# A change to a kernel

A Trainium2 kernel in raw Bass. Each change is traced through the code before it is run; then its result is given, and at the end why.

## The inputs

From the reference program:

~~~python
D_MODEL = 1024
BATCH = 1
SEQ = 512
DEPTH = 2
DEC_BATCH = 8
DEC_SEQ = 1
PAST_LEN = 2048
PAGE_SIZE = 128
N_A_LAYERS = DEPTH // 2
N_B_LAYERS = DEPTH - N_A_LAYERS
H_A = 4
DK_A = D_MODEL // 2 // H_A
DV_A = D_MODEL // H_A
QK_A = H_A * DK_A
VW_A = H_A * DV_A
GATE_RANK = 16
GATE_TAU = 16.0
GLA_CHUNK = 32
IN_A = 2 * QK_A + 2 * VW_A + GATE_RANK
H_B = 8
DH_B = D_MODEL // (2 * H_B)
DV_B = 2 * DH_B
KW_B = H_B * 2 * DH_B
VW_B = H_B * DV_B
Q_BLOCK = 128
N_EXPERTS = 16
N_GROUPS = 4
EXPERTS_PER_GROUP = N_EXPERTS // N_GROUPS
TOP_K = 2
D_FF_EXPERT = D_MODEL // 2
DEEPNORM_ALPHA = (2.0 * DEPTH) ** 0.25
DEEPNORM_BETA = (8.0 * DEPTH) ** -0.25
LN_EPS = 1e-5
RMS_EPS = 1e-6
NEG_BIG = -1e30
kernel_name = 'yoco_gla_diffattn_grouped_moe_step'
~~~

The reference program's inputs, by name, type and shape:

~~~text
x_prompt: float32 [1, 512, 1024]
x_sample: float32 [8, 1, 1024]
c_prompt: float32 [1, 1024]
c_sample: float32 [8, 1024]
state_gla: float32 [1, 8, 4, 128, 256]
cache_k: float32 [160, 128, 8, 128]
cache_v: float32 [160, 128, 8, 128]
page_table: int32 [8, 16]
w_ada: float32 [2, 1024, 6144]
b_ada: float32 [2, 6144]
ln_mix_g: float32 [2, 1024]
ln_mix_b: float32 [2, 1024]
ln_ffn_g: float32 [2, 1024]
ln_ffn_b: float32 [2, 1024]
w_in_a: float32 [1, 1024, 3088]
w_gate_up_a: float32 [1, 16, 512]
b_gate_a: float32 [1, 512]
gn_a: float32 [1, 256]
w_o_a: float32 [1, 1024, 1024]
w_ada_kv: float32 [1024, 2048]
b_ada_kv: float32 [2048]
w_kv: float32 [1024, 2048]
w_q_b: float32 [1, 1024, 1024]
lam_q1: float32 [1, 64]
lam_k1: float32 [1, 64]
lam_q2: float32 [1, 64]
lam_k2: float32 [1, 64]
subln_b: float32 [1, 128]
w_o_b: float32 [1, 1024, 1024]
w_router: float32 [1024, 16]
b_router: float32 [16]
w_exp_gate: float32 [2, 16, 1024, 512]
w_exp_up: float32 [2, 16, 1024, 512]
w_exp_down: float32 [2, 16, 512, 1024]
~~~

## The kernel

This version passes the check below. Parts that the changes do not touch are left out, as marked.

~~~python
import math
from contextlib import ExitStack, nullcontext
import numpy as np
import concourse.bass as bass
from concourse import mybir
F32 = mybir.dt.float32
I32 = mybir.dt.int32
ALU = mybir.AluOpType
ACT = mybir.ActivationFunctionType
AX = mybir.AxisListType
P = 128
D = 1024
KT = D // P
SEQ, NS = 512, 8
TOK = SEQ + NS
TILES = [(i, P) for i in range(SEQ // P)] + [(SEQ // P, NS)]
NTT = len(TILES)
PAST, PAGE = 2048, 128
PAGES = PAST // PAGE
HA, DKA, DVA, CH = 4, 128, 256, 32
HB, DHB, DVB = 8, 64, 128
NE, NG, EPG, FF = 16, 4, 4, 512
DEPTH = 2
ALPHA = (2.0 * DEPTH) ** 0.25
LN_EPS, RMS_EPS, NEG = 1e-5, 1e-6, -1e30
LAM_INIT = 0.8 - 0.6 * math.exp(-0.3 * 1)
# ... lines 27 to 33 stand in the diff
def m_semaphore(nc, name):
    s = nc.alloc_semaphore(name=name)
    held.append(s)
    return nullcontext(s)
def free_semaphores(nc):
    nc.all_engine_barrier()
    nc.clear_and_free_semaphores(list(held))
    held.clear()
    nc.all_engine_barrier()
class Mem:
    pass
def rows_of(ap3, i, n):
    return ap3[0:n, i, :]
def allocate(nc, ctx):
# ... lines 48 to 62 left out
    m.idx = sb("idx", [P, SLOT_TILES], I32)
    m.texp = sb("texp", [1, SLOT_TILES + 1], I32)
    m.full = sb("full", [1, SLOT_TILES], I32)
    m.small = sb("small", [P, 512])
    m.W = sb("arena_w", [P, 24576])
    m.R = sb("arena_r", [P, 9984])
    m.ps = [ctx.enter_context(nc.psum_tensor(f"ps{i}", [P, 512], F32)) for i in range(8)]
    m.psd = lambda n: m.ps[n]
    m.modD = nc.dram_tensor("mod_rows", (NVEC, NS + 1, D), F32).ap()
    m.xmD = nc.dram_tensor("xm_rows", (TOK, D), F32).ap()
# ... lines 73 to 85 left out
def wait(eng, sem, value):
    if not isinstance(value, int) or value > 0:
        eng.wait_ge(sem, value)
# ... lines 89 to 92 left out
def stage_constants(nc, ctx, m):
    s_z = ctx.enter_context(m_semaphore(nc, "const_filled"))
    s_id = ctx.enter_context(m_semaphore(nc, "ident_ok"))
    with nc.Block() as block:
        @block.gpsimd
        def _(g):
# ... lines 99 to 103 left out
            nc.gpsimd.affine_select(out=m.ident[:, :], in_=m.ident[:, :], compare_op=ALU.not_equal, fill=1.0,
                                    base=0, pattern=[[-1, P]], channel_multiplier=1).then_inc(s_id, 1)
# ... lines 106 to 117 left out
def stage_ada(nc, ctx, m, a):
    sem = lambda n: ctx.enter_context(m_semaphore(nc, n))
    c_in, ct_ps, ct_ok = sem("ada_c_in"), sem("ada_ct_ps"), sem("ada_ct_ok")
    w_in = [sem(f"ada_w_in{u}") for u in range(2)]
    b_in = [sem(f"ada_b_in{u}") for u in range(2)]
    mm, ev, copied, summed = (sem(f"ada_{n}") for n in ("mm", "ev", "copied", "summed"))
# ... lines 124 to 135 left out
    with nc.Block() as block:
        @block.sync
        def _(sp):
            sp.dma_start(crow[0:NS, :], a["c_sample"]).then_inc(c_in, 16)
            sp.dma_start(m.R[NS:NS + 1, 0:D], a["c_prompt"]).then_inc(c_in, 16)
            def load(src, i, u, n2):
                sp.dma_start(w[u], pw[src][bass.ds(2 * i + u, 1)].rearrange("a p k n -> p (a k) n")).then_inc(w_in[u], 16)
                sp.dma_start(brow[u], pb[src][bass.ds(2 * i + u, 1)].to_broadcast([NS + 1, D])).then_inc(b_in[u], 16)
            for src, v0, pairs in parts:
# ... lines 145 to 148 left out
                def body(i):
                    for u in range(2):
                        sp.wait_ge(mm, 2 * i + (v0 + u - 1))
                        sp.wait_ge(ev, 2 * i + (v0 + u - 1))
# ... lines 153 to 161 left out
        def _(pe):
# ... lines 163 to 169 left out
            def body(i, v0):
                for u in range(2):
                    pe.wait_ge(w_in[u], 16 * i + 8 * v0 + 16)
                    for n in range(2):
                        last = sample_parts(nc, m, m.ps[n], ct, w[u][:, :, n * 512:(n + 1) * 512])
                    last.then_inc(mm, 1)
                    pe.wait_ge(copied, 2 * i + (v0 + u + 1))
                    if not (v0 == 0 and u == 0 and isinstance(i, int) and i == 0):
                        pe.wait_ge(ev, 2 * i + (v0 + u))
# ... lines 179 to 192 left out
        def _(v):
# ... lines 194 to 197 left out
            def body(i, v0):
                for u in range(2):
# ... lines 200 to 206 left out
                    last.then_inc(ev, 1)
# ... lines 208 to 214 left out
        def _(s):
            def copy(v):
                s.wait_ge(mm, v + 1)
# ... lines 218 to 222 left out
            def store(v, u):
                s.wait_ge(ev, v + 1)
                s.dma_start(m.modD[bass.ds(v, 1)].rearrange("a b n -> (a b) n"), out[u]).then_inc(st[u], 16)
# ... lines 226 to 237 left out
def stage_modulate(nc, ctx, m, name, vec, nvec, have=0, load_x=None, keep_rows=False, ahead=()):
    sem = lambda n: ctx.enter_context(m_semaphore(nc, f"{name}_{n}"))
    mod_in, gate_in, x_in, xm_ok, tr, cp = (sem(n) for n in ("mod_in", "gate_in", "x_in", "xm_ok", "transposed", "copied"))
    rows_out = [sem(f"rows_out{u}") for u in range(2)]
    xm = [m.R[:, u * D:(u + 1) * D] for u in range(2)]
    with nc.Block() as block:
        @block.sync
        def _(sp):
            if not have:
                modulation_rows(sp, m, vec, 0, 2, mod_in)
            if load_x is not None:
                sp.dma_start(m.x[:, 0:NTT - 1, :], load_x[0].rearrange("b (i p) n -> p (b i) n", p=P)).then_inc(x_in, 16)
                sp.dma_start(m.x[0:NS, NTT - 1, :], load_x[1].rearrange("b s n -> (b s) n")).then_inc(x_in, 16)
# ... lines 251 to 263 left out
        def _(v):
            if not have:
                v.wait_ge(mod_in, 32)
            if load_x is not None:
                v.wait_ge(x_in, 32)
# ... lines 269 to 297 left out
def stage_gla_project(nc, ctx, m, a, ahead):
    sem = lambda n: ctx.enter_context(m_semaphore(nc, f"glap_{n}"))
    w_in = [loaded for _, _, loaded in ahead]
# ... lines 301 to 316 left out
    with nc.Block() as block:
        @block.sync
        def _(sp):
            for c in range(6):
                if c >= 2:
# ... lines 322 to 325 left out
                    sp.dma_start(m.wr[c % 2], w_src[:, :, c * 512:(c + 1) * 512]).then_inc(w_in[c % 2], 16)
# ... lines 327 to 332 left out
        def _(pe):
            for c in range(2):
                pe.wait_ge(w_in[c], 16)
# ... lines 336 to 359 left out
            for c in range(4):
                pe.wait_ge(w_in[c % 2], 16 * (c // 2 + 2))
# ... lines 362 to 401 left out
        def _(v):
            v.wait_ge(gd_mm, 1)
            nc.vector.tensor_copy(gd[:, 0:SEQ], m.ps[0][0:16, :])
            nc.vector.tensor_copy(gd[:, SEQ:TOK], m.ps[1][0:16, 0:NS]).then_inc(gd_ev, 1)
# ... lines 406 to 421 left out
def stage_gla_prompt(nc, ctx, m, a):
    sem = lambda n: ctx.enter_context(m_semaphore(nc, f"gla_{n}"))
    fill_ok, tab_ok, zero_ok = sem("fill_ok"), sem("tab_ok"), sem("zero_ok")
    dif_ok, exp_ok, fac_ok, kl_tr, kl_ok, at_mm, at_ok, ds_mm, s_ok, o_mm, o_ev, s_out = (
        sem(n) for n in ("dif_ok", "exp_ok", "fac_ok", "kl_tr", "kl_ok", "at_mm", "at_ok", "ds_mm", "s_ok", "o_mm",
                         "o_ev", "s_out"))
# ... lines 428 to 431 left out
    def take(*shape):
        v = view(m.R, off[0], *shape)
        off[0] += int(np.prod(shape))
        return v
# ... lines 436 to 439 left out
    S = [view(m.W, u * D, HA, DVA) for u in range(2)]
# ... lines 441 to 446 left out
    def odd_even(t):
        pairs = t.rearrange("p h (a b t) -> p h a b t", b=2, t=CH)
        return pairs[:, :, :, 0, :], pairs[:, :, :, 1, :]
    with nc.Block() as block:
        @block.gpsimd
        def _(g):
# ... lines 453 to 456 left out
            nc.gpsimd.affine_select(out=tri, in_=tri, compare_op=ALU.is_ge, fill=0.0, base=0, pattern=[[1, P]],
                                    channel_multiplier=-1).then_inc(tab_ok, 1)
        @block.vector
        def _(v):
            V = nc.vector
            def differences(i):
# ... lines 463 to 480 left out
                V.tensor_tensor(dlast[u], cum[u][:, :, P - 1:P].to_broadcast([P, HA, P]), cum[u], ALU.subtract).then_inc(dif_ok, 1)
            def products(i):
# ... lines 483 to 491 left out
                for n, y in enumerate((k, q)):
                    half = halves(L2[u])[:, :, n, :]
                    V.tensor_tensor(half, halves(y)[:, :, n, :], half, ALU.mult)
                V.tensor_tensor(QE[u], q, QE[u], ALU.mult).then_inc(fac_ok, 1)
            def scores(i):
                v.wait_ge(at_mm, i + 1)
                wait(v, o_mm, i - 1)
                V.tensor_tensor(ats[i % 2], at_ps[i % 2], tri.unsqueeze(1).to_broadcast([P, HA, P]), ALU.mult).then_inc(at_ok, 1)
            def state(i):
                v.wait_ge(ds_mm, i + 1)
                for h in range(HA):
                    new, ds = S[(i + 1) % 2][:, h, :], m.ps[4 + h // 2][:, (h % 2) * DVA:(h % 2 + 1) * DVA]
# ... lines 504 to 614 left out
        def _(sp):
            most = 2 * MIN_PAIRS * P
            sp.dma_start(m.yD[most:SLOTS, :].rearrange("(t p) n -> p t n", p=P),
                         m.lnr[:, 0:1, :].to_broadcast([P, (SLOTS - most) // P, D])).then_inc(y_fill, 16)
# ... lines 619 to 622 left out
def stage_gla_sample(nc, ctx, m, a):
    sem = lambda n: ctx.enter_context(m_semaphore(nc, f"glas_{n}"))
    st_in = [sem(f"st_in{n}") for n in range(NS // 2)]
    eg_ok, sel_ok, dg_ok, vb_mm, s_ok, o_mm, o_out, qs_ok = (sem(n) for n in
# ... lines 627 to 634 left out
    with nc.Block() as block:
# ... lines 636 to 645 left out
        def _(g):
            nc.gpsimd.memset(sel, 0.0).then_inc(sel_ok, 1)
            g.wait_ge(sel_ok, 1)
            nc.gpsimd.affine_select(out=sel.rearrange("r (b n) -> r b n", n=P), in_=sel.rearrange("r (b n) -> r b n", n=P),
                                    compare_op=ALU.not_equal, fill=1.0, base=0, pattern=[[-1, NS], [0, P]],
                                    channel_multiplier=1).then_inc(dg_ok, 1)
# ... lines 652 to 655 left out
        def _(v):
            nc.vector.memset(qsel, 0.0)
            v.drain()
            nc.vector.tensor_copy(qsel[:, :, 0:NS * NS:NS + 1], m.q[:, :, SEQ:TOK]).then_inc(qs_ok, 1)
# ... lines 660 to 695 left out
def stage_mix_output(nc, ctx, m, name, groups, gain, gate_r, factor, w_o, next_vec):
    sem = lambda n: ctx.enter_context(m_semaphore(nc, f"{name}_{n}"))
    gn_in, w_in, eps_ok, sq_ok, sd_ok, row_ok, tr, cp, mm, ev, sh_mm, sh_cp = (sem(n) for n in
# ... lines 699 to 708 left out
    with nc.Block() as block:
        @block.sync
        def _(sp):
            sp.dma_start(gn, gain.partition_broadcast(P)).then_inc(gn_in, 16)
            sp.dma_start(w, w_o.rearrange("(p k) n -> p k n", k=KT)).then_inc(w_in, 16)
# ... lines 714 to 746 left out
        def _(v):
# ... lines 748 to 753 left out
            def squares(n):
# ... lines 755 to 757 left out
                nc.vector.tensor_reduce(out=ss[0:r, i, :], in_=sq[n % 2][0:r, :].rearrange("p (g w) -> p g w", g=groups),
                                        axis=AX.X, op=ALU.add).then_inc(sq_ok, 1)
# ... lines 760 to 773 left out
            for n, (i, r) in enumerate(order):
                v.wait_ge(mm, n + 1)
                banks = (6, 7) if n == 0 else (4, 5) if n % 2 else (6, 7)
                ln.mixed(v, i, r, [m.ps[b] for b in banks]).then_inc(ev, 1)
# ... lines 778 to 782 left out
        def _(pe):
# ... lines 784 to 792 left out
            def project(n):
                i, r = order[n]
                pe.wait_ge(cp, n + 1)
                wait(pe, ev, n - 1)
# ... lines 797 to 800 left out
                last.then_inc(mm, 1)
            transpose(0)
            transpose(1)
            pe.wait_ge(w_in, 16)
# ... lines 805 to 812 left out
            last.then_inc(mm, 1)
# ... lines 814 to 817 left out
class LayerNorm:
    def __init__(self, nc, ctx, m, name):
        sem = lambda n: ctx.enter_context(m_semaphore(nc, f"{name}_ln_{n}"))
# ... lines 821 to 823 left out
        self.tiles = self.sds = self.scales = self.offsets = 0
    def mixed(self, v, i, r, halves):
        nc, m = self.nc, self.m
        for n in range(2):
            c = slice(n * 512, (n + 1) * 512)
# ... lines 829 to 831 left out
    def stats(self, v, i, r):
# ... lines 833 to 841 left out
        self.tiles += 1
        v.wait_ge(self.sd_ok, self.tiles)
# ... lines 844 to 855 left out
        g.wait_ge(self.gained, self.offsets)
        nc.gpsimd.tensor_tensor(m.x[0:r, i, :], m.x[0:r, i, :], m.lnr[0:r, 1, :], ALU.add).then_inc(self.done, 1)
    def scalar(self, s, i, r):
        nc, m = self.nc, self.m
        self.sds += 1
        s.wait_ge(self.var_ok, self.sds)
        nc.scalar.activation(m.rs[0:r, 0, i:i + 1], m.mv[0:r, i, 1:2], ACT.Sqrt, bias=m.small[0:r, 501:502]).then_inc(self.sd_ok, 1)
        s.wait_ge(self.bias_ok, self.sds)
        nc.scalar.activation(m.x[0:r, i, :], m.x[0:r, i, :], ACT.Identity, scale=m.rs[0:r, 0, i:i + 1],
                             bias=m.rs[0:r, 1, i:i + 1]).then_inc(self.scaled, 1)
def expert_weights(nc, ctx, m, l, a):
    return [(n, [view(m.W, (2 * j + u) * 4096, k, 4096 // k) for u in range(2)], a[f"w_exp_{n}"][l],
# ... lines 868 to 883 stand in the diff
        v = view(m.R, off[0], *shape)
        off[0] += int(np.prod(shape))
        return v
    wr, br = take(KT, 32), take(1, NE)[:, 0, :]
    shares = take(1, SEQ + 32)[:, 0, :]
    before = take(NTT + 1, NE)
    L, E, O1, O2, T, RK = (take(NTT, NE) for _ in range(6))
    GS, GM = take(NTT, NG), take(NTT, NG)
    A1, A2, A3 = (take(NTT, 1)[:, :, 0] for _ in range(3))
    G3 = take(NTT, NG)
    valid = take(NTT, 1)[:, :, 0]
    tri = take(1, P)[:, 0, :]
    w16, w4 = take(1, NE)[:, 0, :], take(1, NG)[:, 0, :]
    nt, start, end, zero16 = (take(1, NE)[:, 0, :] for _ in range(4))
# ... lines 898 to 904 stand in the diff
    slot, row = take(2, NTT), take(1, NJ)[:, 0, :]
    reached, token_at, row_hot = take(NJ, SLOT_TILES + 1), take(NJ, SLOT_TILES), take(NJ, P)
    t_e = [P, NTT, NE]
    with nc.Block() as block:
        @block.sync
        def _(sp):
            sp.dma_start(wr[:, :, 0:NE], a["w_router"].rearrange("(p k) n -> p k n", k=KT)).then_inc(w_in, 16)
# ... lines 912 to 919 stand in the diff
            nc.gpsimd.memset(tri, 1.0).then_inc(tri_ok, 1)
            nc.gpsimd.memset(valid, 0.0).then_inc(tri_ok, 1)
            g.wait_ge(tri_ok, 2)
            nc.gpsimd.affine_select(out=tri, in_=tri, compare_op=ALU.is_gt, fill=0.0, base=0, pattern=[[1, P]],
                                    channel_multiplier=-1).then_inc(tab, 1)
            nc.gpsimd.memset(valid[:, 0:NTT - 1], 1.0).then_inc(tab, 1)
# ... lines 926 to 931 stand in the diff
            nc.gpsimd.iota(tile0, pattern=[[P, SLOT_TILES + 1]], base=0, channel_multiplier=0,
                           allow_small_or_imprecise_dtypes=True).then_inc(tab, 1)
            nc.gpsimd.iota(row0, pattern=[[1, P]], base=-P, channel_multiplier=0, allow_small_or_imprecise_dtypes=True).then_inc(tab, 1)
        @block.tensor
        def _(pe):
            pe.wait_ge(w_in, 32)
            pe.wait_ge(wz_ok, 1)
            for k in range(KT):
                g = k % 4
                for bank, t0, n in ((m.ps[0], 0, SEQ), (m.ps[1], SEQ, 32)):
                    last = nc.tensor.matmul(bank[32 * g:32 * g + 32, 0:n], wr[:, k, :], m.xt[:, k, t0:t0 + n],
                                            start=(k < 4), stop=(k >= 4), tile_position=(0, 32 * g))
            last.then_inc(sh_mm, 1)
            pe.wait_ge(sh_cp, 2)
            for i, r in TILES:
                last = nc.tensor.matmul(m.ps[2][0:r, i * NE:(i + 1) * NE], shares[:, i * P:i * P + r], m.fold[:, 0:NE],
# ... lines 948 to 954 stand in the diff
            last = nc.tensor.matmul(m.ps[5][:, 0:NE], m.ones[:, :], before[:, NTT, :], start=True, stop=True)
            last.then_inc(rk_mm, 1)
            for j in range(NJ):
                pe.wait_ge(hot_ok, j + 1)
                last = nc.tensor.matmul(m.ps[4][:, 0:SLOT_TILES], row_hot[:, j, :], token_at[:, j, :],
                                        start=(j == 0), stop=(j == NJ - 1))
            last.then_inc(idx_mm, 1)
        @block.scalar
        def _(s):
            s.wait_ge(sh_mm, 1)
            nc.scalar.copy(shares[:, 0:SEQ], m.ps[0][:, :]).then_inc(sh_cp, 1)
            s.wait_ge(ev, 1)
            nc.scalar.activation(E, L, ACT.Exp).then_inc(ex_ok, 1)
        @block.vector
        def _(v):
            V = nc.vector
            def tt(out, x, y, op):
                last = V.tensor_tensor(out, x, y, op)
                v.drain()
                return last
            def bc(x):
                return x.unsqueeze(2).to_broadcast([P, NTT, x.shape[-1] if False else NE])
            V.memset(wr[:, :, NE:32], 0.0).then_inc(wz_ok, 1)
# ... lines 978 to 981 left out
            v.wait_ge(mm, 1)
            v.wait_ge(w_in, 32)
            v.drain()
            for t0, n, r in ((0, NTT - 1, P), (NTT - 1, 1, NS)):
                V.tensor_tensor(L[0:r, t0:t0 + n, :], m.ps[2][0:r, t0 * NE:(t0 + n) * NE].rearrange("p (i e) -> p i e", e=NE),
                                br[0:r, :].unsqueeze(1).to_broadcast([r, n, NE]), ALU.add)
            v.drain()
            V.tensor_reduce(out=A1, in_=L, axis=AX.X, op=ALU.max)
            v.drain()
            V.tensor_tensor(L, L, bc(A1), ALU.subtract).then_inc(ev, 1)
            v.wait_ge(ex_ok, 1)
            V.tensor_reduce(out=A2, in_=E, axis=AX.X, op=ALU.add)
            v.drain()
            V.reciprocal(A2, A2)
            v.drain()
            tt(E, E, bc(A2), ALU.mult)
            e4 = E.rearrange("p i (g e) -> p i g e", e=EPG)
            pairs = [(x, y) for x in range(EPG) for y in range(x + 1, EPG)]
            for n, (x, y) in enumerate(pairs):
# ... lines 1001 to 1007 stand in the diff
                tt(onehot, score, best.unsqueeze(2).to_broadcast([P, NTT, n]), ALU.is_equal)
                tt(onehot, onehot, weights.unsqueeze(1).to_broadcast([P, NTT, n]), ALU.mult)
                V.tensor_reduce(out=A3, in_=onehot, axis=AX.X, op=ALU.max)
                v.drain()
                tt(onehot, onehot, A3.unsqueeze(2).to_broadcast([P, NTT, n]), ALU.is_equal)
            first_of(GM, GS, A1, w4, NG)
            tt(E.rearrange("p i (g e) -> p i g e", e=EPG), e4, GM.unsqueeze(3).to_broadcast([P, NTT, NG, EPG]), ALU.mult)
            tt(E.rearrange("p i (g e) -> p i g e", e=EPG), e4, GM.unsqueeze(3).to_broadcast([P, NTT, NG, EPG]), ALU.add)
            V.tensor_scalar(E, E, -1.0, None, ALU.add)
            v.drain()
            first_of(O1, E, A1, w16, NE)
            V.scalar_tensor_tensor(out=E, in0=O1, scalar=-4.0, in1=E, op0=ALU.mult, op1=ALU.add)
            v.drain()
            first_of(O2, E, A2, w16, NE)
            tt(A3, A1, A2, ALU.add)
            V.reciprocal(A3, A3)
            v.drain()
            tt(m.wts[:, 0, :], A1, A3, ALU.mult)
            tt(m.wts[:, 1, :], A2, A3, ALU.mult)
            tt(O1, O1, bc(valid), ALU.mult)
            tt(O2, O2, bc(valid), ALU.mult)
            tt(T, O1, O2, ALU.add)
            for i in range(NTT):
# ... lines 1031 to 1039 stand in the diff
            V.memset(zero16, 1.0)
            v.drain()
# ... lines 1042 to 1076 stand in the diff
                v.drain()
                V.tensor_copy(m.dest[:, c, :], slot[:, c, :])
            slot1 = slot.rearrange("p c i -> p (c i)")
            tt(reached, slot1.unsqueeze(2).to_broadcast([P, NJ, SLOT_TILES + 1]),
               tile0.unsqueeze(1).to_broadcast([P, NJ, SLOT_TILES + 1]), ALU.is_ge)
            V.tensor_reduce(out=row, in_=reached, axis=AX.X, op=ALU.add)
            V.tensor_tensor(token_at, reached[:, :, 0:SLOT_TILES], reached[:, :, 1:SLOT_TILES + 1], ALU.subtract)
            tt(tok, tok, valid, ALU.mult)
            V.scalar_tensor_tensor(out=row, in0=row, scalar=float(-P), in1=slot1, op0=ALU.mult, op1=ALU.add)
            by_choice = token_at.rearrange("p (c i) t -> p c i t", i=NTT)
            tt(by_choice, by_choice, tok.unsqueeze(1).unsqueeze(3).to_broadcast([P, 2, NTT, SLOT_TILES]), ALU.mult)
            for j in range(NJ):
                V.tensor_scalar(row_hot[:, j, :], row0, row[:, j:j + 1], None, ALU.is_equal).then_inc(hot_ok, 1)
            v.wait_ge(idx_mm, 1)
            V.tensor_copy(m.idx[:, :], m.ps[4][:, 0:SLOT_TILES])
def stage_experts(nc, ctx, m, l, weights):
    sem = lambda n: ctx.enter_context(m_semaphore(nc, f"moe{l}_{n}"))
    x_in, y_out = ([sem(f"{n}{u}") for u in range(2)] for n in ("x_in", "y_out"))
    x_tr, x_cp, gu_mm, zeroed, e_ok, h_ok, h_tr, h_cp, d_mm, y_v, y_s = (sem(n) for n in
        ("x_tr", "x_cp", "gu_mm", "zeroed", "e_ok", "h_ok", "h_tr", "h_cp", "d_mm", "y_v", "y_s"))
    NT = SLOT_TILES
    FT = FF // P
    wg, wu, wd = (buf for _, buf, _, _, _ in weights)
    wg_in, wu_in, wd_in = (loaded for _, _, _, loaded, _ in weights)
# ... lines 1101 to 1109 left out
    def tiles(eng, step):
        pairs = eng.value_load(m.texp[0:1, NT:NT + 1], min_val=0, max_val=NT // 2 - MIN_PAIRS) + MIN_PAIRS
        for t in range(4):
            step(t // 2, t % 2, t)
        with eng.Fori(2, pairs - 1) as i:
            for u in range(2):
                step(i, u, None)
        step(pairs - 1, 0, None)
        step(pairs - 1, 1, LAST)
        return pairs
    with nc.Block() as block:
# ... lines 1121 to 1136 stand in the diff
                if t is None or t >= 2:
                    g.wait_ge(x_tr, 2 * i + u - 1)
                nc.gpsimd.tensor_copy(ixc[u], m.idx[:, bass.ds(2 * i + u, 1)])
                g.drain()
                g.indirect_dma_start(out=xg[u], out_offset=None, in_=m.xmD,
                                     in_offset=bass.IndirectOffsetOnAxis(ap=ixc[u], axis=0)).then_inc(x_in[u], 16)
            pairs = tiles(g, step)
            for u in range(2):
                g.wait_ge(y_out[u], 16 * pairs)
        @block.tensor
        def _(pe):
            def x_transpose(i, u, first):
                pe.wait_ge(x_in[u], 16 * i + 16)
                if not first:
# ... lines 1151 to 1162 left out
            def both_halves(done, full, product):
                product(0).then_inc(done, 1)
                with pe.If_ne(full.val, 0):
# ... lines 1166 to 1168 left out
            def is_full(tile):
                return pe.value_load(m.full[0:1, tile], min_val=0, max_val=1)
            def down(u, n, wd_value, full):
# ... lines 1172 to 1183 left out
                both_halves(d_mm, full, product)
            def step(i, u, t):
                n = 2 * i + u
                full = is_full(bass.ds(n, 1))
# ... lines 1188 to 1198 left out
                both_halves(gu_mm, full, product)
                if t != 0:
                    full = is_full(bass.ds(n - 1, 1))
# ... lines 1202 to 1208 left out
            pairs = tiles(pe, step)
            full = is_full(bass.ds(2 * pairs - 1, 1))
# ... lines 1211 to 1213 left out
        def _(s):
            def x_copy(u, n):
                s.wait_ge(x_tr, n + 1)
                wait(s, gu_mm, 2 * n - 2)
# ... lines 1218 to 1220 left out
            def h_copy(u, n):
                s.wait_ge(h_tr, n + 1)
                wait(s, d_mm, 2 * n - 2)
                nc.scalar.copy(ht[u], psh[:, :].rearrange("p (k t) -> p k t", t=P)).then_inc(h_cp, 1)
            def y_store(u, n, done):
                s.wait_ge(d_mm, 2 * n + 2)
# ... lines 1227 to 1231 left out
                s.dma_start(m.yD[bass.ds(n * P, P), :], ys[u]).then_inc(y_out[u], 16)
            def step(i, u, t):
                n = 2 * i + u
                s.wait_ge(gu_mm, 2 * n + 2)
# ... lines 1236 to 1246 left out
            pairs = tiles(s, step)
# ... lines 1248 to 1250 left out
        def _(v):
# ... lines 1252 to 1255 left out
            def y_copy(u, n, done):
                v.wait_ge(d_mm, 2 * n + 2)
                wait(v, y_out[u], done)
                V.tensor_copy(ys[u][:, 0:512], psy[0][:, :]).then_inc(y_v, 1)
            def step(i, u, t):
# ... lines 1261 to 1267 left out
            pairs = tiles(v, step)
            y_copy(1, 2 * pairs - 1, 16 * (pairs - 1))
def stage_combine(nc, ctx, m, l, stores=None, next_vec=None):
    sem = lambda n: ctx.enter_context(m_semaphore(nc, f"comb{l}_{n}"))
# ... lines 1272 to 1336 left out
def stage_shared_kv(nc, ctx, m, a, ahead, next_vec):
    sem = lambda n: ctx.enter_context(m_semaphore(nc, f"kv_{n}"))
    w_in = [loaded for _, _, loaded in ahead]
    mm, ev, out, mod_in = sem("mm"), sem("ev"), sem("stored"), sem("next_mod_in")
# ... lines 1341 to 1345 left out
    with nc.Block() as block:
        @block.sync
        def _(sp):
            modulation_rows(sp, m, next_vec, 0, 3, mod_in)
            for c in range(2, 4):
                sp.wait_ge(mm, (NTT - 1) * (c - 1))
                sp.dma_start(m.wr[c % 2], w_src[:, :, c * 512:(c + 1) * 512]).then_inc(w_in[c % 2], 16)
            for j, (t, name) in enumerate(((m.kk, "k"), (m.vv, "v"))):
                sp.wait_ge(ev, 2 * (NTT - 1) * (j + 1))
# ... lines 1355 to 1361 left out
        def _(pe):
            for c in range(4):
                pe.wait_ge(w_in[c % 2], 16 * (c // 2 + 1))
                wait(pe, sh_cp, c)
                sample_parts(nc, m, m.ps[0], m.xt[:, :, SEQ:SEQ + 32], m.wr[c % 2]).then_inc(sh_mm, 1)
                for i in range(NTT - 1):
                    n = c * (NTT - 1) + i
                    wait(pe, ev, n - 3)
# ... lines 1370 to 1372 left out
                    last.then_inc(mm, 1)
# ... lines 1374 to 1386 left out
        def _(v):
            for c in range(4):
                for i in range(NTT - 1):
                    n = c * (NTT - 1) + i
                    v.wait_ge(mm, n + 1)
                    nc.vector.tensor_copy((m.kk, m.vv)[c // 2][:, i, (c % 2) * 512:(c % 2 + 1) * 512],
                                          m.ps[4 + n % 4][:, :]).then_inc(ev, 1)
def stage_queries(nc, ctx, m, a, ahead):
    sem = lambda n: ctx.enter_context(m_semaphore(nc, f"q_{n}"))
    w_in = [loaded for _, _, loaded in ahead]
    mm, ev, smm, sev, qs_out, l_in, l_sum, l_exp, l_row, l_mm, tab0, tab1, tab2, tab3 = (sem(n) for n in
# ... lines 1398 to 1402 left out
    C, CP, GRP, NP = 2 * HB, 32, 4, PAGES + 1
# ... lines 1404 to 1420 left out
    with nc.Block() as block:
        @block.sync
        def _(sp):
            for n, name in enumerate(("lam_q1", "lam_q2", "lam_k1", "lam_k2")):
                sp.dma_start(lrow[:, n * DHB:(n + 1) * DHB], a[name]).then_inc(l_in, 16)
            sp.dma_start(m.pt, a["page_table"].rearrange("b j -> (b j)").unsqueeze(0)).then_inc(pt_in, 16)
# ... lines 1427 to 1431 left out
        def _(g):
            nc.gpsimd.iota(m.dist, pattern=[[1, SEQ]], base=P - SEQ, channel_multiplier=-1,
                           allow_small_or_imprecise_dtypes=True).then_inc(tab0, 1)
            g.wait_ge(tab0, 1)
            nc.gpsimd.affine_select(out=m.dist, in_=m.dist, compare_op=ALU.is_ge, fill=NEG, base=SEQ - P,
                                    pattern=[[-1, SEQ]], channel_multiplier=1).then_inc(tab1, 1)
# ... lines 1438 to 1441 left out
            nc.gpsimd.affine_select(out=odd8, in_=odd8, compare_op=ALU.not_equal, fill=1.0, base=-1,
                                    pattern=[[-2, P // 2]], channel_multiplier=1).then_inc(tab3, 1)
# ... lines 1444 to 1447 left out
            G.iota(nd, pattern=[[P, PAGES]], base=-PAST, channel_multiplier=1, allow_small_or_imprecise_dtypes=True).then_inc(t0, 1)
            G.memset(m.bt[:, PAGES:NP, :], 0.0).then_inc(t0, 1)
            g.wait_ge(t0, 3)
            G.affine_select(out=m.bt[:, PAGES:NP, :], in_=m.bt[:, PAGES:NP, :], compare_op=ALU.is_ge, fill=NEG, base=0,
                            pattern=[[0, 1], [0, C]], channel_multiplier=-1).then_inc(t1, 1)
            for n in range(GRP):
                b3 = m.bmask[n * CP:(n + 1) * CP, :].rearrange("r (h d) -> r h d", d=DVB)
                G.affine_select(out=b3, in_=b3, compare_op=ALU.is_ge, fill=0.0, base=0, pattern=[[-2, HB], [0, DVB]],
                                channel_multiplier=1).then_inc(t1, 1)
                g.wait_ge(t1, 2 * n + 2)
                G.affine_select(out=b3, in_=b3, compare_op=ALU.is_ge, fill=0.0, base=1, pattern=[[2, HB], [0, DVB]],
                                channel_multiplier=-1).then_inc(t1, 1)
                g.wait_ge(t1, 2 * n + 3)
        @block.tensor
        def _(pe):
            for c in range(2):
                pe.wait_ge(w_in[c], 16)
                for j in range(4):
                    n = 4 * c + j
                    wait(pe, ev, n - 1)
# ... lines 1468 to 1470 left out
                    last.then_inc(mm, 1)
# ... lines 1472 to 1478 left out
        def _(s):
            for n in range(HB):
                s.wait_ge(mm, n + 1)
                nc.scalar.activation(m.qt[:, n, :], m.ps[n % 2][:, :], ACT.Copy, scale=DHB ** -0.5).then_inc(ev, 1)
# ... lines 1483 to 1489 left out
        def _(v):
# ... lines 1491 to 1501 left out
            nc.vector.tensor_reduce(out=lsum, in_=lprod.rearrange("p (a b) -> p a b", b=DHB), axis=AX.X, op=ALU.add).then_inc(l_sum, 1)
# ... lines 1503 to 1516 left out
def stage_attention(nc, ctx, m, a):
    sem = lambda n: ctx.enter_context(m_semaphore(nc, f"at_{n}"))
# ... lines 1519 to 1531 left out
    C, CP = 2 * HB, 32
    NP = PAGES + 1
    base = 4608
# ... lines 1535 to 1571 left out
    with nc.Block() as block:
        @block.sync
        def _(sp):
            def load_values(b, p):
# ... lines 1576 to 1585 left out
                for g, page in enumerate(pages):
# ... lines 1587 to 1591 left out
                    sp.dma_start(buf, vs[bass.ds(page, 1)].rearrange("g p n -> p (g n)")).then_inc(loaded, 16)
                if p == (6 if last_seq else 2):
                    sp.dma_start(vn[0:1, :], m.newD[1][bass.ds(b, 1), :]).then_inc(vn_in, 16)
            LAG = 5
            def body(b):
                first = isinstance(b, int) and b == 0
                for j in range(PAGES):
# ... lines 1599 to 1603 left out
                    if j == (0 if first else RING - 1):
                        sp.dma_start(qb, m.qsD[bass.ds(b, 1), :].to_broadcast([P, D])).then_inc(q_in, 16)
                        if first:
                            sp.wait_ge(z_ok, 2)
                        sp.dma_start(kn[0:1, :], m.newD[0][bass.ds(b, 1), :]).then_inc(kn_in, 16)
                    sp.dma_start(kp[j % RING], ks[bass.ds(page, 1)].rearrange("g p n -> p (g n)")).then_inc(k_in[j % RING], 16)
# ... lines 1610 to 1631 left out
        def _(pe):
# ... lines 1633 to 1650 left out
            def values(b, p):
                half = p % 2
# ... lines 1653 to 1660 left out
                elif isinstance(b, int) and b == NS - 1 and p >= 2:
                    pe.wait_ge(v_in[half], 32 * (VG // 2 * b + 2))
                else:
                    pe.wait_ge(v_in[half], 32 * (VG // 2 * b + p // 2 + 1))
# ... lines 1665 to 1723 left out
        def _(s):
            def stage(h):
                wait(s, k_tr, h)
                nc.scalar.copy(khr, m.kk[:, 0:NQ, bass.ds(h * P, P)]).then_inc(kr_ok, 1)
# ... lines 1728 to 1737 left out
            def row_out(b):
# ... lines 1739 to 1744 left out
                s.dma_start(m.osD[bass.ds(b, 1), :], orow).then_inc(o_out, 16)
# ... lines 1746 to 1775 left out
        def _(v):
# ... lines 1777 to 1810 left out
            def sum_page(b, j):
# ... lines 1812 to 1818 left out
                V.tensor_reduce(out=S[:, j, :], in_=prod.rearrange("p (c d) -> p c d", d=DHB),
                                axis=AX.X, op=ALU.add).then_inc(ks_ok, 1)
# ... lines 1821 to 1827 left out
            def body(b):
# ... lines 1829 to 1849 left out
                V.tensor_reduce(out=m1, in_=S.rearrange("p j c -> p c j"), axis=AX.X, op=ALU.max).then_inc(mx_ok, 1)
# ... lines 1851 to 1857 left out
                V.tensor_tensor(S, S, MISC[:, P:P + C].unsqueeze(1).to_broadcast([P, NP, C]), ALU.subtract).then_inc(sh_ok, 1)
# ... lines 1859 to 1863 left out
                V.tensor_copy(lw[:, :, 0:C], lsum.unsqueeze(1).to_broadcast([P, GRP, C])).then_inc(l_ok, 1)
# ... lines 1865 to 1878 left out
def build(nc, a):
    held.clear()
    with ExitStack() as ctx:
# ... lines 1882 to 1892 left out
        weights = expert_weights(nc, ctx, m, 0, a)
# ... lines 1894 to 1908 left out
        weights = expert_weights(nc, ctx, m, 1, a)
# ... lines 1910 to 1928 left out
~~~

## The check

Each version is built for the chip and then run in the instruction-level simulator with its race detector on. The run must end, and the outputs must be finite and agree with the reference within bounds. A version can fail by a data race, a semaphore race, a deadlock, NaN or inf, wrong values, a read of memory that it has not written, or a refusal by the build. The simulator fills memory that was never written with NaN and refuses most reads of bytes that still belong to an earlier tile.

## Change 1, to the kernel above

~~~diff
--- before.py
+++ after.py
@@ -27,7 +27,8 @@
 TAU = 16.0
 SLOT_TILES = (2 * TOK + NE * (P - 1)) // P
 SLOTS = SLOT_TILES * P
-MIN_PAIRS = (-(-2 * TOK // P) + 1) // 2
+MORE = SLOT_TILES - NE
+MIN_PAIRS = NE // 2
 LAST = SLOT_TILES + 1
 NVEC = 6 * DEPTH + 2
 held = []
@@ -868,16 +869,16 @@
              [ctx.enter_context(m_semaphore(nc, f"moe{l}_{n}_in{u}")) for u in range(2)], k)
             for j, (n, k) in enumerate((("gate", KT), ("up", KT), ("down", FF // P)))]
 def load_expert(sp, m, weights, tile, u, free=None):
-    e = sp.value_load(m.texp[0:1, tile], min_val=0, max_val=NE - 1)
+    e = tile if isinstance(tile, int) else sp.value_load(m.texp[0:1, tile], min_val=0, max_val=NE - 1)
     for name, buf, source, loaded, k in weights:
         if free is not None:
-            sp.wait_ge(*free[name])
+            wait(sp, *free[name])
         sp.dma_start(buf[u].rearrange("p k n -> p (k n)"),
                      source[bass.ds(e, 1)].rearrange("a (p k) n -> p (a k n)", k=k)).then_inc(loaded[u], 16)
 def stage_route(nc, ctx, m, l, a, weights):
     sem = lambda n: ctx.enter_context(m_semaphore(nc, f"route{l}_{n}"))
-    w_in, ln_in, tab, mm, ev, sel_ok, rk_mm, hot_ok, idx_mm, tri_ok, te_ok = (sem(n) for n in
-        ("w_in", "ln_in", "tab", "mm", "ev", "sel_ok", "rk_mm", "hot_ok", "idx_mm", "tri_ok", "te_ok"))
+    w_in, ln_in, tab, mm, ev, sel_ok, rk_mm, hot_ok, idx_mm, tri_ok = (sem(n) for n in
+        ("w_in", "ln_in", "tab", "mm", "ev", "sel_ok", "rk_mm", "hot_ok", "idx_mm", "tri_ok"))
     ex_ok, wz_ok, sh_mm, sh_cp = (sem(n) for n in ("ex_ok", "wz_ok", "sh_mm", "sh_cp"))
     off = [2 * D]
     def take(*shape):
@@ -898,7 +899,8 @@
     tmp16 = take(1, NE)[:, 0, :]
     lim = take(1, NE)[:, 0, :]
     cmp_ = take(SLOT_TILES, NE)
-    cmp2 = take(SLOT_TILES, NE)
+    cmp2 = take(MORE, NE)
+    first, far = take(1, NE)[:, 0, :], take(NTT, NE)
     tix, tef = take(1, SLOT_TILES)[:, 0, :], take(1, SLOT_TILES)[:, 0, :]
     NJ = 2 * NTT
     tok, tile0, row0 = take(1, NTT)[:, 0, :], take(1, SLOT_TILES + 1)[:, 0, :], take(1, P)[:, 0, :]
@@ -912,8 +914,8 @@
             sp.dma_start(br, a["b_router"].partition_broadcast(P)).then_inc(w_in, 16)
             sp.dma_start(m.lnr[:, 0, :], a["ln_ffn_g"][l].partition_broadcast(P)).then_inc(ln_in, 16)
             sp.dma_start(m.lnr[:, 1, :], a["ln_ffn_b"][l].partition_broadcast(P)).then_inc(ln_in, 16)
-            sp.wait_ge(te_ok, 1)
-            load_expert(sp, m, weights[0:2], slice(0, 1), 0)
+            load_expert(sp, m, weights, 0, 0)
+            load_expert(sp, m, weights[0:2], 1, 1)
             sp.wait_ge(ln_in, 32)
         @block.gpsimd
         def _(g):
@@ -926,6 +928,7 @@
             nc.gpsimd.memset(valid[0:NS, NTT - 1:NTT], 1.0).then_inc(tab, 1)
             nc.gpsimd.iota(w16, pattern=[[-1, NE]], base=NE, channel_multiplier=0, allow_small_or_imprecise_dtypes=True).then_inc(tab, 1)
             nc.gpsimd.iota(w4, pattern=[[-1, NG]], base=NG, channel_multiplier=0, allow_small_or_imprecise_dtypes=True).then_inc(tab, 1)
+            nc.gpsimd.iota(first, pattern=[[P, NE]], base=0, channel_multiplier=0, allow_small_or_imprecise_dtypes=True).then_inc(tab, 1)
             nc.gpsimd.iota(tix, pattern=[[1, SLOT_TILES]], base=0, channel_multiplier=0,
                            allow_small_or_imprecise_dtypes=True).then_inc(tab, 1)
             nc.gpsimd.iota(tok, pattern=[[P, NTT]], base=0, channel_multiplier=1, allow_small_or_imprecise_dtypes=True).then_inc(tab, 1)
@@ -948,7 +951,7 @@
                                         start=True, stop=True)
             last.then_inc(mm, 1)
             pe.wait_ge(sel_ok, 1)
-            pe.wait_ge(tab, 9)
+            pe.wait_ge(tab, 10)
             nc.tensor.matmul(m.ps[3][:, 0:NTT * NE], m.ones[:, :], before[:, 0:NTT, :].rearrange("p i e -> p (i e)"),
                              start=True, stop=False)
             nc.tensor.matmul(m.ps[3][:, 0:NTT * NE], tri, T.rearrange("p i e -> p (i e)"), start=False, stop=True)
@@ -1001,7 +1004,7 @@
                 tt(G3 if n else GS, e4[:, :, :, x], e4[:, :, :, y], ALU.add)
                 if n:
                     tt(GS, GS, G3, ALU.max)
-            v.wait_ge(tab, 9)
+            v.wait_ge(tab, 10)
             def first_of(onehot, score, best, weights, n):
                 V.tensor_reduce(out=best, in_=score, axis=AX.X, op=ALU.max)
                 v.drain()
@@ -1031,9 +1034,9 @@
                 tt(before[:, i + 1, :], before[:, i, :], T[:, i, :], ALU.add)
             v.nop().then_inc(sel_ok, 1)
             v.wait_ge(rk_mm, 1)
-            V.tensor_scalar(nt, m.ps[5][:, 0:NE], 0.0, None, ALU.is_gt)
-            v.drain()
-            for c in range(1, NTT):
+            V.tensor_scalar(nt, m.ps[5][:, 0:NE], float(P), None, ALU.is_gt)
+            v.drain()
+            for c in range(2, NTT):
                 V.tensor_scalar(tmp16, m.ps[5][:, 0:NE], float(c * P), None, ALU.is_gt)
                 v.drain()
                 tt(nt, nt, tmp16, ALU.add)
@@ -1042,35 +1045,38 @@
             V.tensor_tensor_scan(end, zero16, nt, 0.0, ALU.mult, ALU.add)
             v.drain()
             tt(start, end, nt, ALU.subtract)
-            V.tensor_scalar(start, start, float(P), None, ALU.mult)
-            v.drain()
+            V.tensor_scalar(far, m.ps[3][:, 0:NTT * NE].rearrange("p (i e) -> p i e", e=NE), float(P), None, ALU.is_ge)
+            V.scalar_tensor_tensor(out=lim, in0=start, scalar=float(P), in1=first, op0=ALU.mult, op1=ALU.subtract)
+            v.drain()
+            V.tensor_scalar(lim, lim, float((NE - 1) * P), None, ALU.add)
             V.tensor_tensor(RK, m.ps[3][:, 0:NTT * NE].rearrange("p (i e) -> p i e", e=NE),
-                            start.unsqueeze(1).to_broadcast([P, NTT, NE]), ALU.add)
-            v.drain()
-            tt(cmp_, end.unsqueeze(1).to_broadcast([P, SLOT_TILES, NE]), tix.unsqueeze(2).to_broadcast([P, SLOT_TILES, NE]), ALU.is_le)
-            V.tensor_reduce(out=tef, in_=cmp_, axis=AX.X, op=ALU.add)
-            v.drain()
-            V.tensor_scalar(tef, tef, float(NE - 1), None, ALU.min)
-            v.drain()
-            V.tensor_copy(m.texp[0:1, 0:SLOT_TILES], tef[0:1, :])
-            V.tensor_tensor(lim, start, m.ps[5][:, 0:NE], ALU.add)
-            v.drain()
-            V.tensor_scalar(start, start, 1.0 / P, None, ALU.mult)
-            V.tensor_scalar(lim, lim, 1.0 / P, -0.5, ALU.mult, ALU.add)
-            v.drain()
-            tt(cmp_, start.unsqueeze(1).to_broadcast([P, SLOT_TILES, NE]), tix.unsqueeze(2).to_broadcast([P, SLOT_TILES, NE]), ALU.is_le)
-            tt(cmp2, lim.unsqueeze(1).to_broadcast([P, SLOT_TILES, NE]), tix.unsqueeze(2).to_broadcast([P, SLOT_TILES, NE]), ALU.is_gt)
-            tt(cmp_, cmp_, cmp2, ALU.mult)
-            V.tensor_reduce(out=tef, in_=cmp_, axis=AX.X, op=ALU.add)
-            v.drain()
-            V.tensor_copy(m.full[0:1, :], tef[0:1, :])
-            v.drain()
-            half = SLOT_TILES // 2
-            V.tensor_scalar(tef[0:1, 0:half], tix[0:1, 0:SLOT_TILES:2], end[0:1, NE - 1:NE], None, ALU.is_lt)
-            v.drain()
-            V.tensor_reduce(out=tmp16[0:1, 0:1], in_=tef[0:1, 0:half], axis=AX.X, op=ALU.add)
-            v.drain()
-            V.tensor_scalar(m.texp[0:1, SLOT_TILES:SLOT_TILES + 1], tmp16[0:1, 0:1], float(-MIN_PAIRS), None, ALU.add).then_inc(te_ok, 1)
+                            first.unsqueeze(1).to_broadcast([P, NTT, NE]), ALU.add)
+            v.drain()
+            tt(far, far, lim.unsqueeze(1).to_broadcast([P, NTT, NE]), ALU.mult)
+            tt(RK, RK, far, ALU.add)
+            one = cmp_[0:1, 0:MORE, :]
+            tt(one, end[0:1].unsqueeze(1).to_broadcast([1, MORE, NE]), tix[0:1, 0:MORE].unsqueeze(2).to_broadcast([1, MORE, NE]), ALU.is_le)
+            V.tensor_copy(m.texp[0:1, 0:NE], tix[0:1, 0:NE])
+            V.tensor_reduce(out=tef[0:1, 0:MORE], in_=one, axis=AX.X, op=ALU.add)
+            v.drain()
+            V.tensor_scalar(m.texp[0:1, NE:SLOT_TILES], tef[0:1, 0:MORE], float(NE - 1), None, ALU.min)
+            V.scalar_tensor_tensor(out=lim[0:1], in0=m.ps[5][0:1, 0:NE], scalar=1.0 / P, in1=start[0:1], op0=ALU.mult, op1=ALU.add)
+            v.drain()
+            V.tensor_scalar(lim[0:1], lim[0:1], -1.5, None, ALU.add)
+            v.drain()
+            tt(one, start[0:1].unsqueeze(1).to_broadcast([1, MORE, NE]), tix[0:1, 0:MORE].unsqueeze(2).to_broadcast([1, MORE, NE]), ALU.is_le)
+            tt(cmp2[0:1], lim[0:1].unsqueeze(1).to_broadcast([1, MORE, NE]), tix[0:1, 0:MORE].unsqueeze(2).to_broadcast([1, MORE, NE]), ALU.is_gt)
+            tt(one, one, cmp2[0:1], ALU.mult)
+            V.tensor_reduce(out=tef[0:1, 0:MORE], in_=one, axis=AX.X, op=ALU.add)
+            V.tensor_scalar(m.full[0:1, 0:NE], m.ps[5][0:1, 0:NE], float(P // 2), None, ALU.is_gt)
+            v.drain()
+            V.tensor_copy(m.full[0:1, NE:SLOT_TILES], tef[0:1, 0:MORE])
+            half = MORE // 2
+            V.tensor_scalar(tef[0:1, MORE:MORE + half], tix[0:1, 0:MORE:2], end[0:1, NE - 1:NE], None, ALU.is_lt)
+            v.drain()
+            V.tensor_reduce(out=tmp16[0:1, 0:1], in_=tef[0:1, MORE:MORE + half], axis=AX.X, op=ALU.add)
+            v.drain()
+            V.tensor_copy(m.texp[0:1, SLOT_TILES:SLOT_TILES + 1], tmp16[0:1, 0:1])
             for c, O in enumerate((O1, O2)):
                 tt(O, O, RK, ALU.mult)
                 V.tensor_reduce(out=slot[:, c, :], in_=O, axis=AX.X, op=ALU.add)
@@ -1121,16 +1127,13 @@
         @block.sync
         def _(sp):
             def step(i, u, t):
-                if t == 0:
-                    sp.wait_ge(x_in[0], 16)
-                    load_expert(sp, m, weights[2:3], slice(0, 1), 0)
-                elif t == 1:
-                    load_expert(sp, m, weights, slice(1, 2), 1)
-                else:
-                    load_expert(sp, m, weights, bass.ds(2 * i + u, 1), u,
-                                {"gate": (gu_mm, 4 * i + (2 * u - 2)), "up": (gu_mm, 4 * i + (2 * u - 2)),
-                                 "down": (d_mm, 4 * i + (2 * u - 2))})
-            tiles(sp, step)
+                if t == 0 or t == 1:
+                    return
+                n = 2 * i + u
+                load_expert(sp, m, weights[0:2], bass.ds(n, 1), u, {"gate": (gu_mm, 2 * n - 2), "up": (gu_mm, 2 * n - 2)})
+                load_expert(sp, m, weights[2:3], bass.ds(n - 1, 1), 1 - u, {"down": (d_mm, 2 * n - 4)})
+            pairs = tiles(sp, step)
+            load_expert(sp, m, weights[2:3], bass.ds(2 * pairs - 1, 1), 1, {"down": (d_mm, 4 * pairs - 4)})
         @block.gpsimd
         def _(g):
             def step(i, u, t):
~~~

### Trace

1. Hunks in diff order.
   - Constants: `MORE = SLOT_TILES - NE` is new. `MIN_PAIRS` goes from 5 to `NE // 2` = 8.
   - `load_expert`: an int tile means that expert directly. `sp.wait_ge` becomes `wait(sp, ...)`. Semaphore `te_ok` goes.
   - Scratch in `m.R`: `cmp2` shrinks, `first` and `far` are new.
   - Sync queue of the route: the wait on `te_ok` goes. All three matrices of expert 0 load into half 0, and gate/up of expert 1 into half 1, of `m.W`.
   - GpSimd: an iota for `first`, one more `tab` increment. Both waits on `tab` become 10.
   - Vector: `nt`, `lim`, `far`, `RK`, `texp`, `full` are recomputed, reading PSUM banks 3 and 5.
   - Expert stage, sync queue: steps 0 and 1 are empty, later steps load gate/up of tile n and down of tile n-1, and one load follows the loop.

2. Sizes. `SLOT_TILES` = (1040 + 16*127)//128 = 24, so `MORE` = 8 and `SLOTS` = 3072. Every expert owns tile e, and overflow starts at tile 16. Can overflow exceed 8 tiles? An expert with k overflow tiles holds at least 128k+1 of the 1040 assignments, so the sum of k is at most 8. Each expert has at most 520 tokens, so at most 4. Thresholds 128, 256, 384, 512 in `range(2, NTT)` plus the first comparison count exactly those 4. It fits.

3. Slots. `end` is the running sum of `nt` and `start` is `end - nt`, in tiles. `lim` = 128*start - 128*e + 15*128. Rank r < 128 gives 128e + r. Rank 128 gives 128e + 128 + 128*start - 128e + 1920 = 128*(start+16), the expert's first overflow slot. Rank 511 with start 2 gives 511 + 128*17 = 2687, which is tile 20, row 127: overflow tiles 18, 19, 20 for ranks 128 to 511, as required. The ranks in bank 3 start at zero, because `tri` is strict (`is_gt`). The maximum slot is below 3072. Invalid rows have zeroed `O1` and `O2`, so slot 0, and `tt(tok, tok, valid, ALU.mult)` removes their contribution.

4. Tables. For overflow j, `texp[16+j]` counts experts with `end <= j`: with `nt` = (0,2,1,0...), `end` = (0,2,3,3...), so j=0 gives 1, j=2 gives 2, and j=3 gives 16, clipped to 15. `full` for the first tile is n > 64. For overflow, j must lie at or above `start` and below n/128 + start - 1.5, which says n - 128*(1+j-start) > 64. Can two experts both satisfy it? The limit is at most `end` - 0.5, so only j inside an expert's own interval passes, and the sum is 0 or 1. The pair count tests 0, 2, 4, 6 < K, giving ceil(K/2) in 0..4. `tiles` bounds it with `NT//2 - MIN_PAIRS` = 4, so `pairs` runs from 8 to 12.

5. Ordering on Vector. The Trainium skill's VectorE page warns that the pipeline flush does not make a same-engine read-after-write safe, so each chain needs a wait or an explicit drain. `lim` from `scalar_tensor_tensor` is drained before the add of 1920, and the add is drained before `tt(far, far, lim...)`, which itself drains. `one` drains inside `tt` before the reduce, and `tef` drains before the `min`. `lim[0:1]` drains twice. The second `tef[0:1, 0:MORE]` drains before `m.full[0:1, NE:SLOT_TILES]` is copied. The pair test writes `tef` columns 8..11, apart from the columns being copied, and 12 is within 24. `tmp16` drains before its copy. No link lacks its drain.

6. Operand legality. `far` and `RK` read bank 3 with at most an SBUF second operand. The new `lim[0:1]` takes bank 5 as `in0` and SBUF `start` as `in1`. The PSUM page of the Trainium skill allows one PSUM tensor input per VectorE instruction, so both are legal. Outputs are SBUF. The 1-partition operands all start at partition 0. The PE writes only bank 4 after `rk_mm`, so no bank is shared with these reads.

7. Scratch. `cmp2` falls from 384 to 128 words, while `first` and `far` add 16 + 80, so `m.R` use falls by 160. `one` lies within `cmp_`. `first` is written by iota on all partitions before any use: the increments are tri, two `valid` memsets, w16, w4, first, tix, tok, tile0, row0, which is 10. Both waits on `tab` ask for all ten, so no subset can satisfy them.

8. Early loads in the route. Do `m.W` words 4096.., 12288.. and 16384.. have another user then? The route's scratch is in `m.R` from 2*D, and the matmuls read `wr` (here an `m.R` view), `m.xt`, `m.fold`, `m.ones` and scratch. Where `m.xt` and the others lie is left out, as is the previous stage's use of `m.W`. On the printed lines, route already loaded gate and up half 0 into this arena, and nothing printed in the block touches it otherwise. Expert 0 and 1 are constants, so `texp` need not be ready and removing `te_ok` leaves no waiter. The later `value_load`s are in the next block, as the PE's loads of `m.full` were.

9. Weight counts. Old: one load per pair on each `loaded[u]`. New gate/up: tile 0 in half 0, tile 1 in half 1, then tile n in half n%2. New down: tile 0 in the route, tile n-1 into half 1-u at step n, the last after the loop. At step n=2 down tile 1 goes into half 1; at n=3 tile 2 goes into half 0; at the last step, n=15 for `pairs` 8, tile 14 goes into half 0; the trailing load puts tile 15 into half 1. Each tile is loaded once, in order, so the increments per semaphore are unchanged.

10. Buffer reuse. `gu_mm` and `d_mm` rise by 2 per tile, as the waits `2 * n + 2` show. Gate/up tile n waits for 2n-2, meaning tile n-2 is done with that half. Down tile n-1 waits for 2n-4, meaning tile n-3 is done. At n=2 that is 0, and `wait` skips it, correct because half 1 of down is still unused. The trailing load waits for 4*pairs-4 = 2*(2*pairs-2), meaning tile 2*pairs-3 is done. No half is overwritten early, and no two loads of one semaphore are in flight together: each later load follows a product that had to consume the earlier one.

11. Deadlock question. PE step n performs gate/up n, then down n-1. For n=1 it needs gate/up 1 and down 0, all issued in the route. For n=2 the sync queue needs `gu_mm` 2, met by tile 0, and then gives down 1. For general n it needs down n-3, which PE finishes at step n-2. The last down follows d_mm for tile 2*pairs-3, done in PE step 2*pairs-2. No cycle. Dropping the wait on `x_in[0]` removes only pacing.

12. Unused and empty tiles. An empty expert's tile has index 0 rows and gathers token 0; its output is finite and no token selects it. `yD` fill starts at 2*8*128 = 2048, with 8 tiles broadcast; tiles 0..15 are always written since `pairs` is at least 8.

13. Weighing. Slots, tables, drains, counts and reuse all close. The riskiest new access is the down load running one tile behind, closed by `{"down": (d_mm, 2 * n - 4)}`; next is the early filling of `m.W`, whose earlier users are in left-out lines. The forecast is a pass, with that arena as the residual doubt.

Verdict before the run: it passes the check (chance of passing: 87 in 100).

### Result

The version passed the check. It also gave the right result on a Trainium2 chip.

## Why change 1 passed

A near version failed with a data race:

~~~text
RaceCondition: Single-core race (core 0)
WRITE(arena_r) without proper synchronization with prior op READ(arena_r) which is DVE instruction #382, but this WRITE is only synchronized with DVE instructions through #381.
Prior Instruction I-2497 : DVE TensorCopy out=[dt.int32@full_set+16:[[24, 1], [1, 8]]] in=[dt.float32@arena_r_set+4396:[[9984, 1], [1, 8]]] 
[cut]
~~~

From that version to this one:

~~~diff
--- before.py
+++ after.py
@@ -869,7 +869,9 @@
              [ctx.enter_context(m_semaphore(nc, f"moe{l}_{n}_in{u}")) for u in range(2)], k)
             for j, (n, k) in enumerate((("gate", KT), ("up", KT), ("down", FF // P)))]
-def load_expert(sp, m, weights, tile, u):
+def load_expert(sp, m, weights, tile, u, free=None):
     e = tile if isinstance(tile, int) else sp.value_load(m.texp[0:1, tile], min_val=0, max_val=NE - 1)
     for name, buf, source, loaded, k in weights:
+        if free is not None:
+            wait(sp, *free[name])
         sp.dma_start(buf[u].rearrange("p k n -> p (k n)"),
                      source[bass.ds(e, 1)].rearrange("a (p k) n -> p (a k n)", k=k)).then_inc(loaded[u], 16)
@@ -1071,7 +1073,7 @@
             V.tensor_copy(m.full[0:1, NE:SLOT_TILES], tef[0:1, 0:MORE])
             half = MORE // 2
-            V.tensor_scalar(tef[0:1, 0:half], tix[0:1, 0:MORE:2], end[0:1, NE - 1:NE], None, ALU.is_lt)
-            v.drain()
-            V.tensor_reduce(out=tmp16[0:1, 0:1], in_=tef[0:1, 0:half], axis=AX.X, op=ALU.add)
+            V.tensor_scalar(tef[0:1, MORE:MORE + half], tix[0:1, 0:MORE:2], end[0:1, NE - 1:NE], None, ALU.is_lt)
+            v.drain()
+            V.tensor_reduce(out=tmp16[0:1, 0:1], in_=tef[0:1, MORE:MORE + half], axis=AX.X, op=ALU.add)
             v.drain()
             V.tensor_copy(m.texp[0:1, SLOT_TILES:SLOT_TILES + 1], tmp16[0:1, 0:1])
@@ -1129,11 +1131,8 @@
                     return
                 n = 2 * i + u
-                sp.wait_ge(gu_mm, 2 * n - 2)
-                load_expert(sp, m, weights[0:2], bass.ds(n, 1), u)
-                wait(sp, d_mm, 2 * n - 4)
-                load_expert(sp, m, weights[2:3], bass.ds(n - 1, 1), 1 - u)
+                load_expert(sp, m, weights[0:2], bass.ds(n, 1), u, {"gate": (gu_mm, 2 * n - 2), "up": (gu_mm, 2 * n - 2)})
+                load_expert(sp, m, weights[2:3], bass.ds(n - 1, 1), 1 - u, {"down": (d_mm, 2 * n - 4)})
             pairs = tiles(sp, step)
-            sp.wait_ge(d_mm, 4 * pairs - 4)
-            load_expert(sp, m, weights[2:3], bass.ds(2 * pairs - 1, 1), 1)
+            load_expert(sp, m, weights[2:3], bass.ds(2 * pairs - 1, 1), 1, {"down": (d_mm, 4 * pairs - 4)})
         @block.gpsimd
         def _(g):
~~~

The easiest break is in the Vector chain that fills the tables. `V.tensor_copy(m.full[0:1, NE:SLOT_TILES], tef[0:1, 0:MORE])` reads `tef` columns 0 to 7, and the pair test follows with no drain between them. It is safe because it writes elsewhere: `tef[0:1, MORE:MORE + half]` is columns 8 to 11, inside the 24 words of `tef`. The drain after it then orders the reduce.

The near version wrote `tef[0:1, 0:half]`, columns 0 to 3, in that place. Its message names the prior read as a TensorCopy of 8 elements from `arena_r` to `full_set+16`, which is that copy into `m.full`. The instruction that makes the unsynchronized WRITE is cut off in the message, but the code leaves only the pair test: it is the next Vector instruction, a drain follows it, and the repair moves just its columns, the other changed lines being the waits. "Only synchronized with DVE instructions through #381" fits a drain standing before the copy and none after it.

The deciding rule comes from the message: a Vector write over bytes that the preceding Vector instruction reads needs synchronization with that read, which this chain gets from its drains. The VectorE page of the Trainium skill measures only read-after-write staleness, so harm from this order on a chip is not shown. The moved waits keep the same thresholds before the same loads.

The trace in hindsight. The forecast was right. Step 5 decided it: the pair test "writes `tef` columns 8..11, apart from the columns being copied", which is exactly what the near version lacked, although step 13 ranked the down load as the riskier place. 

Step 8 rested on left-out lines for earlier users of `m.W` and the place of `m.xt`. Steps 10 and 11 rested partly on left-out product lines for two increments per tile. The pass settles these doubts for the checker, and the chip run gave the right result.

To carry over. When a change reuses a scratch buffer in a chain on one Vector queue, check each write against the columns that the instructions since the last drain or covering wait read as well as against earlier writes; without a drain or a covering wait between them the columns must be disjoint.
